# A change to a kernel

A Trainium2 kernel in Tile. Each change is traced through the code before it is run; then its result is given, and at the end why.

## The inputs

From the reference program:

~~~python
D_MODEL = 1024
BATCH = 1
SEQ = 2048
DEPTH = 1
DEC_BATCH = 8
DEC_SEQ = 16
PAST_LEN = 128
CHUNK = 64
GDN_HEADS = 4
GDN_HEAD_DIM = 128
GDN_WIDTH = GDN_HEADS * GDN_HEAD_DIM
SC_WIDTH = D_MODEL - GDN_WIDTH
GDN_CONV = 4
SC_CONV = 3
D_FF = -(-8 * D_MODEL // (3 * 256)) * 256
EPS = 1e-6
OFF_QKV = 3 * GDN_WIDTH
OFF_Z = OFF_QKV + GDN_WIDTH
OFF_B = OFF_Z + GDN_HEADS
OFF_A = OFF_B + GDN_HEADS
OFF_SB = OFF_A + SC_WIDTH
OFF_SC = OFF_SB + SC_WIDTH
IN_DIM = OFF_SC + SC_WIDTH
kernel_name = 'hybrid_gdn_shortconv_stream_step'
_drawn_inputs = setup_inputs
def setup_inputs(seed: int = 0) -> dict:
    key = jax.random.key(seed)
    ks = jax.random.split(key, 24)
    f32 = jnp.float32
    def nrm(k, shape, scale):
        return jax.random.normal(k, shape, f32) * scale
    def gain(k, shape):
        return 1.0 + 0.02 * jax.random.normal(k, shape, f32)
    dt = jnp.exp(jax.random.uniform(ks[9], (DEPTH, GDN_HEADS), f32, np.log(1e-3), np.log(1e-1)))
    return {
        'x_prompt': nrm(ks[0], (BATCH, SEQ, D_MODEL), 1.0),
        'x_sample': nrm(ks[1], (DEC_BATCH, DEC_SEQ, D_MODEL), 1.0),
        'cache_gdn_conv': nrm(ks[2], (DEPTH, DEC_BATCH, GDN_CONV - 1, 3 * GDN_WIDTH), 1.0),
        'state_gdn': nrm(ks[3], (DEPTH, DEC_BATCH, GDN_HEADS, GDN_HEAD_DIM, GDN_HEAD_DIM), 0.05),
        'cache_sc_conv': nrm(ks[4], (DEPTH, DEC_BATCH, SC_CONV - 1, SC_WIDTH), 1.0),
        'norm_mix_pre': gain(ks[5], (DEPTH, D_MODEL)),
        'w_in': nrm(ks[6], (DEPTH, D_MODEL, IN_DIM), D_MODEL ** -0.5),
        'conv_qkv_w': nrm(ks[7], (DEPTH, GDN_CONV, 3 * GDN_WIDTH), GDN_CONV ** -0.5),
        'a_log': jnp.log(jax.random.uniform(ks[8], (DEPTH, GDN_HEADS), f32, 1.0, 16.0)),
        'dt_bias': dt + jnp.log(-jnp.expm1(-dt)),
        'gdn_norm_w': gain(ks[10], (DEPTH, GDN_HEAD_DIM)),
        'conv_sc_w': nrm(ks[11], (DEPTH, SC_CONV, SC_WIDTH), SC_CONV ** -0.5),
        'w_o': nrm(ks[12], (DEPTH, D_MODEL, D_MODEL), D_MODEL ** -0.5),
        'norm_mix_post': gain(ks[13], (DEPTH, D_MODEL)),
        'norm_ffn_pre': gain(ks[14], (DEPTH, D_MODEL)),
        'w_gate': nrm(ks[15], (DEPTH, D_MODEL, D_FF), D_MODEL ** -0.5),
        'w_up': nrm(ks[16], (DEPTH, D_MODEL, D_FF), D_MODEL ** -0.5),
        'w_down': nrm(ks[17], (DEPTH, D_FF, D_MODEL), D_FF ** -0.5),
        'norm_ffn_post': gain(ks[18], (DEPTH, D_MODEL)),
    }
def setup_inputs(seed=0):
    import zlib
    import numpy as np
    out = dict(_drawn_inputs(seed))
    spreads = {}
    factors = {'gdn_norm_w': 5.744, 'norm_mix_post': 3.327, 'norm_ffn_pre': 3.429, 'norm_ffn_post': 5.037}
    for name, (base, spread) in spreads.items():
        noise = np.random.default_rng([zlib.crc32(name.encode()), seed]).standard_normal(out[name].shape)
        drawn = base * np.exp(spread * noise) if base else spread * noise
        out[name] = __import__('jax').numpy.asarray(drawn.astype(out[name].dtype))
    for name, factor in factors.items():
        out[name] = (out[name] * factor).astype(out[name].dtype)
    return out
~~~

## The kernel

This version passes the check below. Parts that the changes do not touch are left out, as marked.

~~~python
from contextlib import ExitStack
import numpy as np
import concourse.bass as bass
import concourse.tile as tile
from concourse import mybir
from concourse._compat import with_exitstack
F32 = mybir.dt.float32
F32R = mybir.dt.float32r
BF16 = mybir.dt.bfloat16
AF = mybir.ActivationFunctionType
ALU = mybir.AluOpType
PSUM = bass.MemoryType.PSUM
DRAM = bass.MemoryType.DRAM
P = 128
D = 1024
KD = D // P
H = 4
DFF = 2816
NF = DFF // P
NT = 17
SAMPLE = 16
NS = 8
LS = 16
EPS = 1e-6
NEG = -1.0e30
GROUPS = [[0, 1, 2], [3, 4, 5, 6], [7, 8, 9, 10], [11, 12, 16], [13, 14, 15]]
PLACE = {t: (gi, i) for gi, g in enumerate(GROUPS) for i, t in enumerate(g)}
MAXT = max(len(g) for g in GROUPS)
W1 = MAXT * P
WF = max(W1, 2 * P + NS * (LS + 3))
RAWG = -1
AX = mybir.AxisListType
# ... lines 33 to 40 stand in the diff
NPD, NPT, NPG = 3, 2, 2
NR, NKV, NACC = 3, 2, 3
XKB = 4
NHX = 2
NWB = 12
NDA = 6
NDR = 4
NWE = 4
NSP = 2
NDQ = 12
NDW = 21
FGROUPS = [list(range(0, 6)), list(range(6, 12)), list(range(12, 17))]
FPLACE = {t: (gi, i) for gi, g in enumerate(FGROUPS) for i, t in enumerate(g)}
FCHUNKS = [range(0, 4), range(4, 8), range(8, 12), range(12, 16), range(16, 22)]
FCH = {f: (ch, kk) for ch, c in enumerate(FCHUNKS) for kk, f in enumerate(c)}
CONSTS = {"ident": (0, 128), "ones": (128, 256), "tri_p": (256, 384), "tri_s": (384, 512),
          "blk_s": (512, 640), "smask": (640, 648), "neg_p": (648, 776), "neg_s": (776, 904)}
NCONST = 1416
def shape_constants():
    c = np.zeros((P, NCONST), np.float32)
    i = np.arange(P)
    c[:, 0:128] = np.eye(P)
    c[:, 128:256] = 1.0
    c[:, 256:384] = i[:, None] <= i[None, :]
    same = (i[:, None] // LS) == (i[None, :] // LS)
    c[:, 384:512] = same & (i[:, None] <= i[None, :])
    c[:, 512:640] = same
    c[:, 648:776] = np.where(c[:, 256:384] > 0, 0.0, NEG)
    c[:, 776:904] = np.where(c[:, 384:512] > 0, 0.0, NEG)
    c[:, 640:648] = (i[:, None] // LS) == np.arange(NS)[None, :]
    e = np.arange(512)[None, :]
    c[:, 904:1416] = e // 16 == 2 * (e % 16) + i[:, None] // 16 % 2
    return c
@with_exitstack
def kernel_body(
    ctx: ExitStack,
    tc: tile.TileContext,
    x,
    xT,
    xs0,
    w_in,
    w_ba,
    w_o,
    w_gu,
    w_dn,
    conv_w,
    sc_w,
    cache_c,
    cache_s,
    state,
    vecs,
    rows_,
    gates,
    gsc,
    consts,
    y,
    conv_p,
    sc_p,
    state_p,
    conv_s,
    sc_s,
    state_s,
):
    nc = tc.nc
    V, A, G, T = nc.vector, nc.scalar, nc.gpsimd, nc.tensor
# ... lines 106 to 115 left out
    x2d = [dram.tile([P, D], F32, name=f"x2d{t}") for t in range(NT)]
# ... lines 117 to 130 left out
    def rstd(small, ss, n, scale, eps, tag):
        m = small.tile([P, n], F32, tag=tag[0] + "m", name=tag + "m")
        V.tensor_scalar(out=m, in0=ss, scalar1=scale, scalar2=eps, op0=ALU.mult, op1=ALU.add)
        r = small.tile([P, n], F32, tag=tag + "r", name=tag + "r")
        G.tensor_tensor(out=r, in0=m, in1=neghalf[:, :n], op=ALU.pow)
        return r
# ... lines 137 to 140 left out
    ps_o, ps_a = ExitStack(), ExitStack()
    ps_p = ctx.enter_context(ExitStack())
    with ExitStack() as ph:
# ... lines 144 to 147 left out
        small = ph.enter_context(tc.tile_pool(name="small", bufs=2))
# ... lines 149 to 162 left out
        inner = ph.enter_context(ExitStack())
# ... lines 164 to 167 left out
        cp = inner.enter_context(tc.tile_pool(name="cp", bufs=2))
# ... lines 169 to 184 left out
        def split(xk, k, c, hi, lo):
# ... lines 186 to 188 left out
            V.scalar_tensor_tensor(l[:, :c], xk[:, :c], g_pre[:, k:k + 1],
                                   h[:, :c].bitcast(F32), op0=ALU.mult, op1=ALU.subtract)
            hi.append(h)
            lo.append(l)
        def x_rows_load(tiles, i, nx):
            if not i:
                nx["ss"] = small.tile([P, 2 * MAXT], F32, tag="xss", name="xss")
            nx["xt"] = []
            for q in range(2):
                xt = cp.tile([P, W1], F32, tag="x", name="xt")
                with tc.issue_after(wloads[-1].ins):
                    nc.sync.dma_start(out=xt, in_=x[tiles[i], :, q * 512:(q + 1) * 512])
                nx["xt"].append(xt)
        def x_rows(i, nx):
            for q, xt in enumerate(nx["xt"]):
                acc = nx["ss"][:, q * MAXT + i:q * MAXT + i + 1]
                with tc.issue_after(mark["A"].ins):
                    A.activation(xt, xt, AF.Square, accum_out=acc)
        def x_spread(tiles, nx):
            n = len(tiles)
            ss = nx["ss"]
            V.tensor_add(ss[:, :n], ss[:, :n], ss[:, MAXT:MAXT + n])
            nx["rb"] = spread(rstd(small, ss[:, :n], n, 1.0 / D, EPS, "x"), n)
            nx["hi"], nx["lo"], nx["xk"] = [], [], []
        def x_load(tiles, k, nx):
            c, (gi, _) = len(tiles) * P, PLACE[tiles[0]]
            xk = xbuf() if k < KD - 2 else cp.tile([P, W1], F32, tag="x", name="xt")
            o = sum(len(g) for g in GROUPS[:gi]) * P
            with tc.issue_after(wloads[-1].ins):
                nc.sync.dma_start(out=xk[:, :c], in_=xT[k, :, o:o + c])
            nx["xk"].append(xk)
        def x_norm(tiles, k, nx):
            c, xk = len(tiles) * P, nx["xk"][k]
            with tc.issue_after(mark["V"].ins):
# ... lines 223 to 227 left out
        def weights(j, gi):
# ... lines 229 to 231 left out
            if not (gi <= late or (gi == RAWG and j % 2)):
                wloads.append(nc.sync.dma_start(out=w2.bitcast(F32), in_=wsplit[j]))
                while stores:
                    stores.pop()()
# ... lines 236 to 243 left out
            wloads.append(wload)
            while stores:
                stores.pop()()
            if gi == late:
                stores.append(lambda: nc.sync.dma_start(out=wsplit[j], in_=w2.bitcast(F32)))
# ... lines 249 to 251 left out
        def fetch():
            if order:
                j, gi = order.pop(0)
                pending.append((j, *weights(j, gi)))
# ... lines 256 to 260 left out
        def taps(acc, raw, w, n):
            for d in range(n - 1):
                r = V.scalar_tensor_tensor(acc, raw(d), w[:, d:d + 1], acc, op0=ALU.mult, op1=ALU.add)
# ... lines 264 to 271 left out
        def conv_qkv(tiles, ci, ps, dst, rb):
# ... lines 273 to 276 left out
            acc = cp.tile([P, WF], F32, tag="acc", name="acc", bufs=NACC)
# ... lines 278 to 288 left out
            if rb is None and npr == n:
                A.activation(acc[:, :f], ps[:, :f], AF.Copy, scale=w[:, 3:4])
            else:
                A.activation(acc[:, :f], R[:, 3:3 + f], AF.Copy, scale=w[:, 3:4])
            mark["V"] = taps(acc[:, :f], lambda d: R[:, d:d + f], w, 4)
            mark["A"] = A.activation(dst[:, :pc], acc[:, :pc], AF.Silu)
            if npr < n:
                A.activation(sl(dst[:, pc:c]), segments(acc, pc, 0, 3 + LS)[:, :, 3:], AF.Silu)
# ... lines 297 to 301 left out
        def sumsq(ps, n, ss, h):
            sq = cp.tile([P, W1], F32, tag="cs", name="sq")
            A.activation(sq[:, :n * P], ps[:, :n * P], AF.Square)
            V.tensor_reduce(out=ss[:, :4 * n].rearrange("p (t h) -> p h t", h=H)[:, h], in_=sq[:, :n * P].rearrange("p (t d) -> p t d", d=P),
                            axis=AX.X, op=ALU.add)
        def sm(nm, w=4 * MAXT):
            return small.tile([P, w], F32, tag=nm, name=nm)
        def finish_block(j, ps, g):
            tiles, n, rb = g["tiles"], g["n"], g["rb"]
            c = n * P
            pc = g["npr"] * P
            kind, h = BLOCKS[j]
            if kind == "k":
                o = gp.tile([P, W1], F32, tag="kT", name="kT", bufs=H)
                conv_qkv(tiles, 4 + h, ps, o, rb)
                g["kT"].append(o)
# ... lines 318 to 322 left out
            if kind == "q":
                o = gp.tile([P, W1], F32, tag="qT", name="qT", bufs=H)
                conv_qkv(tiles, h, ps, o, rb)
                g["qT"].append(o)
# ... lines 327 to 352 left out
            if kind == "H":
                cs = g["cs"]
                g["acc"] = acc = cp.tile([P, WF], F32, tag="acc", name="acc", bufs=NACC)
# ... lines 356 to 366 left out
                mark["A"] = A.activation(acc[:, :f], u[:, 2:2 + f], AF.Copy, scale=w[:, 2:3])
                mark["V"] = taps(acc[:, :f], lambda d: u[:, d:d + f], w, 3)
            if kind == "B":
                acc = g["acc"]
                last = h == 3 and g["gi"] + 1 == len(GROUPS)
                yo = wk.tile([P, W1], F32, tag="ye", name="yo") if last else cp.tile([P, W1], F32, tag="cs", name="yo")
                V.tensor_mul(yo[:, :pc], acc[:, :pc], ps[:, :pc])
                if pc < c:
                    V.tensor_mul(v(yo), segments(acc, pc, 0, 2 + LS)[:, :, 2:], v(ps))
                if rb is not None:
                    V.tensor_mul(yo[:, :c], yo[:, :c], rb[:, :c])
                if last:
                    last_stores.append((mixs[g["gi"]][:, h, :], yo[:, :c]))
# ... lines 380 to 395 left out
        def gate_rates(g):
# ... lines 397 to 408 left out
            V.scalar_tensor_tensor(ab[:, :m], yv[:, :m], -1.0, yv[:, :m], op0=ALU.mult, op1=ALU.max)
# ... lines 410 to 412 left out
            V.scalar_tensor_tensor(cr[:, :m], u[:, :m], -1.0, e[:, :m], op0=ALU.add, op1=ALU.subtract)
# ... lines 414 to 422 left out
        def gate_sums(g):
# ... lines 424 to 440 left out
            with tc.issue_after(A.activation(tl[:, :m], tl[:, :m], AF.Exp).ins):
# ... lines 442 to 458 left out
            grow = dram.tile([4 * MAXT, P], F32, name=f"grow{g['gi']}")
# ... lines 460 to 462 left out
        def decay_mask(g):
            dt, nG = g["dt"], g["nG"]
            with tc.issue_after(mark["V"].ins):
                for i, t in enumerate(g["tiles"]):
                    for h in range(H):
                        V.scalar_tensor_tensor(dt[:, i, h, :], dt[:, i, h, :], nG[:, 4 * i + h:4 * i + h + 1],
                                               neg_s if t == SAMPLE else neg_p, op0=ALU.add, op1=ALU.add)
# ... lines 470 to 473 left out
        def key_norms(g):
            m = 4 * g["n"]
            ssk, c2, rt = g["ssk"], sm("c2"), sm("rt")
            V.tensor_scalar_add(ssk[:, :m], ssk[:, :m], EPS)
# ... lines 478 to 525 left out
        def level_a(g):
# ... lines 527 to 531 left out
            for i in range(npr):
                for h in range(H):
                    q = (4 * i + h) * 32
                    for b in (0, 64):
                        r1, r2 = slice(b, b + 32), slice(b + 32, b + 64)
                        T.matmul(ps[r2, q:q + 32], AU[r1, i, h, r2], td[r1, i, h, :], start=True, stop=True)
# ... lines 538 to 544 left out
        def level_b(g):
            npr, ud, xs = g["npr"], g["ud"], g["xs"]
            ps = bank()
            for i in range(npr):
                for h in range(H):
                    q = (4 * i + h) * 32
                    for b in (0, 64):
                        r1, r2 = slice(b, b + 32), slice(b + 32, b + 64)
                        T.matmul(ps[r2, q:q + 32], ud[r2, i, h, :], xs[r2, i, h, 0:32], start=True, stop=True)
                        T.matmul(ps[r1, q:q + 32], xs[r2, i, h, 0:32], ud[r2, i, h, :], start=True, stop=True)
            p4 = lambda r: ps[r, 0:128 * npr].rearrange("p (t h c) -> p t h c", t=npr, h=H)
            for b in (0, 64):
                r1, r2 = slice(b, b + 32), slice(b + 32, b + 64)
                V.tensor_scalar_mul(U[r1, :npr, :, r2], p4(r1), -1.0)
                if b == 0:
                    V.tensor_scalar_mul(AU[r2, :npr, :, r1], p4(r2), -1.0)
# ... lines 561 to 583 left out
        def out_norm(g, i, o):
            sso = small.tile([P, H], F32, tag="sso", name="sso")
            for h in range(H):
                A.activation(junko, o[:, h, :], AF.Square, accum_out=sso[:, h:h + 1])
            e = small.tile([P, H], F32, tag="sqe", name="sqe")
            V.tensor_scalar(out=e, in0=g["ssq"][:, 4 * i:4 * i + 4], scalar1=EPS, scalar2=P * P * EPS, op0=ALU.add, op1=ALU.mult)
            V.tensor_add(e, e, sso)
            f = rstd(small, e, H, 1.0 / P, 0.0, "of")
            for h in range(H):
                A.activation(o[:, h], o[:, h], AF.Copy, scale=f[:, h:h + 1])
        def out_turn(g, i, o):
# ... lines 595 to 598 left out
            V.scalar_tensor_tensor(ot, h4(ps), g_hd, g["sz"][:, :, i * P:(i + 1) * P], op0=ALU.mult, op1=ALU.mult)
            if i + 1 < g["npr"] or g["gi"] + 1 < len(GROUPS):
                nc.scalar.dma_start(out=mixo[g["tiles"][i]], in_=ot)
            else:
                last_stores.append((mixo[g["tiles"][i]], ot))
# ... lines 604 to 608 left out
        def chunk(g, i):
# ... lines 610 to 615 left out
            for h in range(H):
                q = 4 * i + h
                V.scalar_tensor_tensor(r[:, h], ps[:, h * P:(h + 1) * P], g["neG"][:, q:q + 1], g["vt"][:, h, i],
                                       op0=ALU.mult, op1=ALU.add)
# ... lines 620 to 637 left out
            for h in range(H):
                V.scalar_tensor_tensor(Sn[:, h, :], S[:, h, :], g["eL"][:, 4 * i + h:4 * i + h + 1],
                                       ps[:, h * P:(h + 1) * P], op0=ALU.mult, op1=ALU.add)
# ... lines 641 to 650 left out
        def sample_start(g, i):
# ... lines 652 to 656 left out
            G.tensor_tensor(out=kl, in0=g["kt"][:, :, i, :], in1=bc(g["tl"][:, 4 * i:4 * i + 4]), op=ALU.mult)
# ... lines 658 to 660 left out
        def sample_head(g, i, h):
# ... lines 662 to 674 left out
            V.scalar_tensor_tensor(r[:, h, :], ps[:, :P], smp["neG"][:, h:h + 1], g["vt"][:, h, i, :],
                                   op0=ALU.mult, op1=ALU.add)
# ... lines 677 to 704 left out
        def plan(g, nx, events):
            gi, n, npr = g["gi"], g["n"], g["npr"]
            def at(t, f, *a):
                events.setdefault(t, []).append(lambda: f(*a))
# ... lines 709 to 713 left out
            rates, sums, decay, mask, norms, pairs, load, store, levels, chunks = PLAN[n if gi else 0]
# ... lines 715 to 755 left out
            else:
                at(64, ahead, g)
        def ahead(g):
# ... lines 759 to 771 left out
        region = ph.enter_context(ExitStack())
        region.enter_context(tc.manual_schedule(engines={mybir.EngineType.PE}))
        tiles = GROUPS[0]
# ... lines 775 to 779 left out
        for k in range(KD):
            raw = (U if k < 4 else AU)[:, k % 4].rearrange("p h c -> p (h c)")[:, :c]
            nc.sync.dma_start(out=raw, in_=xs0[k])
            raws.append(raw)
# ... lines 784 to 787 left out
        for k, raw in enumerate(raws):
# ... lines 789 to 793 left out
            else:
                A.activation(sq[:, :c], raw, AF.Square)
                sqs.append(sq)
        for k in range(KD):
            matmuls(firsts[0], pending[0][1:], hi, lo, c, [k])
        fetch()
        for q in range(1, NPD):
            matmuls(firsts[q], pending[q][1:], hi, lo, c, range(KD))
        psn = tbank()
        for k, sq in enumerate(sqs):
            for i in range(n):
                T.matmul(psn[:, 2 * i:2 * i + 1], sq[:, i * P:(i + 1) * P], ones[:, 0:1], start=(k == 0 and i == 0),
                         stop=(k == 3 and i == n - 1), skip_group_check=True)
        rx = rstd(small, psn[:, :2 * n].rearrange("p (t c) -> p t c", c=2)[:, :, 0], n, 1.0 / D, EPS, "x")
        started = mark["hi"].ins
        inputs = ExitStack()
        inputs.enter_context(tc.issue_after(started))
        late()
        cw = gp.tile([P, 12, 4], F32, name="cw")
        scw = gp.tile([P, 4, 3], F32, name="scw")
        nc.scalar.dma_start(out=cw, in_=conv_w)
        nc.scalar.dma_start(out=scw, in_=sc_w)
        cch = gp.tile([P, 12, NS, 3], F32, name="cch")
        sch = gp.tile([P, 4, NS, 2], F32, name="sch")
        nc.scalar.dma_start(out=cch, in_=cache_c)
        nc.scalar.dma_start(out=sch, in_=cache_s)
        hist = gp.tile([P, 12, 3], F32, name="hist")
        shist = gp.tile([P, 4, 2], F32, name="shist")
        G.memset(hist, 0.0)
        G.memset(shist, 0.0)
        al = gp.tile([P, 4], F32, name="al")
        nega = gp.tile([P, 4], F32, name="nega")
        nc.scalar.dma_start(out=al, in_=gates[0].partition_broadcast(P))
        A.activation(nega, al, AF.Exp)
        V.tensor_scalar_mul(nega, nega, -1.0)
        gsct = gp.tile([16, 1], F32, name="gsct")
        nc.scalar.dma_start(out=gsct, in_=gsc)
        gbia = gp.tile([16, 1], F32, name="gbia")
        V.memset(gbia, 0.0)
        nc.scalar.dma_start(out=gbia[4:8, :], in_=gates[1].unsqueeze(1))
        wba_r = gp.tile([P, KD, 8], F32, name="wba_r")
        nc.scalar.dma_start(out=wba_r, in_=w_ba)
        inputs.close()
        wba = gp.tile([P, KD, 16], F32R, name="wba")
        A.copy(wba[:, :, 0:8], wba_r)
        V.tensor_sub(wba[:, :, 8:16], wba_r, wba[:, :, 0:8].bitcast(F32))
        gps = gate_matmuls(hi, lo, n)
        rb = spread(rx, n)
        rb2 = small.tile([P, W1], F32, tag="rb2", name="rb2", bufs=1)
        V.tensor_mul(rb2[:, :c], rb[:, :c], rb[:, :c])
        G.memset(U, 0.0)
        events = {}
        for gi, tiles in enumerate(GROUPS):
            g = new_group(gi, hi, lo, rb)
            if gi == 0:
                g["rb2"] = rb2
            nx = {} if gi + 1 < len(GROUPS) else None
            plan(g, nx, events)
            c = len(tiles) * P
            for slot, j in enumerate(SEQS[gi > 0]):
                jj, *w = pending.pop(0)
                assert jj == j
                early = gi == 0 and slot < NPD
                ps = firsts[slot] if early else psd.tile([P, 512], F32, tag="d", name="dbank")
                for s, ks in enumerate((range(0, 3), range(3, 6), range(6, 8))):
                    if not early:
                        matmuls(ps, w, hi, lo, c, ks)
# ... lines 861 to 867 stand in the diff
                            gate_products(g, gps)
                    for f in events.pop(3 * slot + s, ()):
                        f()
            if nx is not None:
                next_rows(gi + 1, nx)
                hi, lo, rb = nx["hi"], nx["lo"], None
            events = {t - 3 * len(BLOCKS): f for t, f in events.items()}
            if SAMPLE in tiles:
                nc.scalar.dma_start(out=conv_s, in_=cch)
                nc.scalar.dma_start(out=sc_s, in_=sch)
        for t in sorted(events):
            for f in events[t]:
                f()
        region.close()
        nc.scalar.dma_start(out=state_p, in_=now["S"])
        nc.scalar.dma_start(out=conv_p, in_=hist)
        nc.scalar.dma_start(out=sc_p, in_=shist)
        inner.close()
        op = ps_o.enter_context(tc.tile_pool(name="op", bufs=1, reuse_waits="tile", side="right"))
        oa = ps_a.enter_context(tc.tile_pool(name="oa", bufs=1, reuse_waits="tile", side="right"))
        pft = ps_p.enter_context(tc.tile_pool(name="pft", bufs=3, space=PSUM, reuse_waits="tile"))
        gpost = op.tile([P, D], F32, name="gpost")
        ojunk = op.tile([P, 512], BF16, name="ojunk")
        spare = [op.tile([P, D], F32, tag="hx", name="hx"), op.tile([P, KD, P], F32, tag="ht", name="ht"),
                 oa.tile([P, KD, P], F32, tag="mr", name="mr")]
        wo = {k: [oa.tile([P, D], F32R, name=f"{nm}{k}") for nm in ("woh", "wol")] for k in reversed(range(KD))}
        woh, wol = ([wo[k][q] for k in range(KD)] for q in range(2))
        ready_m = []
        def mix_split(v):
            mh = oa.tile([P, KD // 2, P], F32R, tag="mh", name="mh", bufs=3)
            ml = oa.tile([P, KD // 2, P], F32R, tag="ml", name="ml", bufs=3)
            A.copy(mh, v)
            V.tensor_sub(ml, v, mh.bitcast(F32))
            return mh, ml
        for k in range(KD):
            wh, wl = wo[k]
            if k < len(early_w):
                for q, v in enumerate(early_w[k]):
                    a, b = (h4(w[:, 512 * q:512 * q + 512]) for w in (wh, wl))
                    A.copy(a, v)
                    V.tensor_sub(b, v, a.bitcast(F32))
            else:
                wr = op.tile([P, D], F32, tag="xo", name="wor", bufs=2)
                nc.sync.dma_start(out=wr, in_=w_o[k])
                A.copy(wh, wr)
                V.tensor_sub(wl, wr, wh.bitcast(F32))
            if k < 2:
                ready_m.append(mix_split(early_m[k]))
# ... lines 916 to 922 stand in the diff
                nc.sync.dma_start(out=mr[0], in_=mixo[t])
                gi, i = PLACE[t]
# ... lines 925 to 930 stand in the diff
                for j in range(4):
                    k = 4 * kh + j
                    for ci, (m_, w_) in enumerate(((mh, woh), (mh, wol), (ml, woh))):
                        for n in range(2):
                            T.matmul(pss[n], m_[:, j, :], w_[k][:, n * 512:(n + 1) * 512],
                                     start=(k == 0 and ci == 0), stop=(k == KD - 1 and ci == 2))
            ss = op.tile([P, 4], F32, tag="oss", name="oss", bufs=2)
            for n in range(2):
                A.activation(ojunk, pss[n], AF.Square, accum_out=ss[:, n:n + 1])
            V.tensor_add(ss[:, 0:1], ss[:, 0:1], ss[:, 1:2])
            r = rstd(op, ss[:, 0:1], 1, 1.0 / D, EPS, "ox")
            for n in range(2):
                c = slice(n * 512, (n + 1) * 512)
                V.scalar_tensor_tensor(pss[n], pss[n], r, gpost[:, c], op0=ALU.mult, op1=ALU.mult)
                V.tensor_add(xt[:, c], xt[:, c], pss[n])
            nc.scalar.dma_start(out=x2d[t], in_=xt)
            for n in range(2):
                A.activation(ojunk, xt[:, n * 512:(n + 1) * 512], AF.Square, accum_out=ss[:, 2 + n:3 + n])
            V.tensor_add(ss[:, 2:3], ss[:, 2:3], ss[:, 3:4])
            r = rstd(op, ss[:, 2:3], 1, 1.0 / D, EPS, "oy")
            hx = op.tile([P, D], F32, tag="hx", name="hx") if t else spare[0]
            V.tensor_scalar_mul(hx, xt, r)
            ht = op.tile([P, KD, P], F32, tag="ht", name="ht") if t else spare[1]
            for n in range(2):
                ps = pft.tile([P, 512], F32, tag="t", name="ftbank")
                for q in range(4):
                    k = 4 * n + q
                    T.transpose(ps[:, q * P:(q + 1) * P], hx[:, k * P:(k + 1) * P], ident)
                V.tensor_mul(ht[:, 4 * n:4 * n + 4, :], ps.rearrange("p (k c) -> p k c", k=4),
                             g_ffn[:, 4 * n:4 * n + 4].unsqueeze(2).broadcast_to([P, 4, P]))
            gi, i = FPLACE[t]
# ... lines 962 to 967 stand in the diff
        nbank[0] += 1
        pool, tag = (psd, "d") if i < NPD else (pst, "t") if i < NPD + NPT else (pft, "t")
        return pool.tile([P, 512], F32, tag=tag, name="fbank")
    dring, dprep, cast, wl = {}, [], [], []
    def down_chunk(ch):
        c = len(FCHUNKS[ch]) // 2
        def load(q):
            r = []
            for f in (FCHUNKS[ch][2 * q], FCHUNKS[ch][2 * q + 1]):
                t = dr.tile([P, D], F32, tag="dr", name="dr", bufs=4)
                with tc.issue_after(wl[0].ins) if not dring else ExitStack():
                    nc.sync.dma_start(out=t, in_=w_dn[f])
                r += [t[:, :512], t[:, 512:]]
            return r
        def part(i, q):
            b11, b12, b21, b22 = raw[q]
            if i == 1:
                V.tensor_sub(b11, b12, b11)
            elif i == 2:
                V.tensor_sub(b12, b22, b12)
            elif i == 3:
                V.tensor_sub(b11, b22, b11)
            elif i == 5:
                V.tensor_sub(b11, b11, b21)
            v = (b11, b11, b12, b11, b21, b11, b22)[i]
            n = len(dring)
            m = n % NDW
            pool, b = (dr, NDR) if m < NDR else (da, NDQ) if m < NDR + NDQ else (dn, NDW - NDR - NDQ)
            w = pool.tile([P, 2, 512], F32R, tag="dw", name="dw", bufs=b)
            with tc.issue_after(cast[0].ins) if cast else ExitStack():
                A.copy(w[:, 0], v)
            e = V if n % 3 == 2 else G
            e.tensor_tensor(out=w[:, 1], in0=v, in1=w[:, 0].bitcast(F32), op=ALU.subtract)
            dring[ch, i, q] = w
        raw = {}
        for lo in range(0, c, 2):
            qs = range(lo, min(lo + 2, c))
            for q in qs:
                raw[q] = load(q)
                yield
            for i in range(7):
                for q in qs:
                    part(i, q)
                    yield
    def prep_step(n):
        for _ in range(n):
            if dprep:
                try:
                    next(dprep[0])
                except StopIteration:
                    dprep.pop(0)
    dorder = range(len(FCHUNKS))
    late = ctx.enter_context(ExitStack())
    KH = KD // 2
    PARTS = ("B11", "T3", "T1", "T2", "B21", "T4", "B22")
    HW = max(len(g) for g in FGROUPS) * P // 2
    with ExitStack() as ph:
        fp = ph.enter_context(tc.tile_pool(name="fp", bufs=1, reuse_waits="tile"))
        def ffn_load(gi, fs):
            hw = len(FGROUPS[gi]) * P // 2
            for k in range(KD):
                h = fs.tile([P, 2 * HW], F32, tag="h", name="fh", bufs=KD)
# ... lines 1030 to 1034 left out
        def ffn_sums(gi, hs, fs):
            hw = len(FGROUPS[gi]) * P // 2
            t3, t2 = [], []
            for k in range(KH):
                b11, b12, b21, b22 = blocks(gi, hs, k)
                t3.append(fs.tile([P, HW], F32, tag="t3", name="ft3", bufs=KH)[:, :hw])
                V.tensor_sub(t3[k], b22, b12)
                V.tensor_sub(b12, b12, b11)
                if gi:
                    t2.append(fs.tile([P, HW], F32, tag="t2", name="ft2", bufs=KH)[:, :hw])
                    V.tensor_sub(t2[k], b22, b12)
                else:
                    t2.append(b12)
            return t3, t2
        def ffn_prep(gi, hs, sums):
# ... lines 1050 to 1052 left out
            for nm in PARTS:
                for k in range(KH):
# ... lines 1055 to 1065 left out
                    X[nm][0].append(h)
                    X[nm][1].append(l)
                yield X
        with tc.tile_pool(name="fs", bufs=1, reuse_waits="tile") as fs:
            hs = list(ffn_load(0, fs))
            prep = ffn_prep(0, hs, ffn_sums(0, hs, fs))
            for t in range(O_SPLIT, O_SPLIT + len(PARTS)):
                hid = next(prep)
                o_tile(t)
# ... lines 1075 to 1080 left out
        def gu_weights(gi, f):
            pool = fb if (gi * NF + f) % 2 else fe
            rg = pool.tile([P, D], F32, tag="rg", name="rg")
            ru = pool.tile([P, D], F32, tag="ru", name="ru")
# ... lines 1085 to 1113 left out
        def ffetch(n=7):
            if n == 7 and not forder:
                return
            if not fpend or len(fpend[-1][2]) == 7:
                gi, f = forder.pop(0)
                fpend.append((gi, f, [], gu_weights(gi, f)))
            for _ in range(n):
                fpend[-1][2].append(next(fpend[-1][3]))
# ... lines 1122 to 1138 left out
        for t in range(O_SPLIT + len(PARTS), NT):
            if t == NT - 1:
                ffetch(NWE)
            o_tile(t)
# ... lines 1143 to 1145 left out
        side = ExitStack()
        fd = side.enter_context(tc.tile_pool(name="fd", bufs=1, reuse_waits="tile", side="right"))
        ffetch(7 - NWE)
        def gate_up(gi, f, X, banks):
            n = len(FGROUPS[gi])
            hw = n * P // 2
            g_, f_, W, _ = fpend.pop(0)
# ... lines 1153 to 1166 left out
            (V if gi else G).tensor_tensor(out=s7, in0=s7, in1=s5, op=ALU.add)
# ... lines 1168 to 1171 left out
            (V if gi else G).tensor_tensor(out=s7, in0=s7, in1=u2, op=ALU.add)
# ... lines 1173 to 1201 left out
        held, first_parts = {}, []
        for gi in range(len(FGROUPS)):
# ... lines 1204 to 1207 left out
            for f in range(NF):
                gate_up(gi, f, hid, gu_start(gi, f, hid))
                if gi + 1 < len(FGROUPS):
                    if 4 <= f < 4 + KD:
                        with tc.issue_after(wl[0].ins):
                            hs.append(next(hload))
                    if f == NF - 6:
                        t3 = ffn_sums(gi + 1, hs, fd)
                elif f == 10:
                    side.close()
                    dr = late.enter_context(tc.tile_pool(name="dr", bufs=1, reuse_waits="tile", side="right"))
                    c = len(FCHUNKS[0]) // 2
                    a = dr.tile([P, 2, c * P], F32, name="ar0")
                    with tc.issue_after(wl[0].ins):
                        nc.sync.dma_start(out=a, in_=partd[0][0][0, :, 0:2].rearrange("p i q c -> p i (q c)"))
                    first_parts = [dr.tile([P, 2, c * P], F32R, name=f"as0{i}") for i in range(2)]
                    for i, b in enumerate(first_parts):
                        A.copy(b[:, 0], a[:, i])
                        V.tensor_sub(b[:, 1], a[:, i], b[:, 0].bitcast(F32))
                    dprep += [down_chunk(ch) for ch in dorder]
                    prep_step(2)
                elif 10 < f <= 10 + NDR:
                    prep_step(1)
    with ExitStack() as ph:
        da = ph.enter_context(tc.tile_pool(name="da", bufs=1, reuse_waits="tile"))
        dn = ph.enter_context(tc.tile_pool(name="dn", bufs=1, reuse_waits="tile"))
        MC = max(len(c) for c in FCHUNKS)
        def acc_add(dst, ps, eng=V):
            if eng is V:
                V.tensor_add(dst, dst, ps)
            else:
                G.tensor_tensor(out=dst, in0=dst, in1=ps, op=ALU.add)
        def rows(u):
            gi, j = u
            g, hw = FGROUPS[gi][0] * P, len(FGROUPS[gi]) * P // 2
            n = P if j < len(FGROUPS[gi]) // 2 else 64
            return [(g + j * P, n), (g + hw + j * P, n)]
        yr = y.rearrange("t p d -> (t p) d")
        def load_x2(xt, p0, r0, n):
            while n:
                t, o = divmod(r0, P)
                m = min(n, P - o)
                nc.sync.dma_start(out=xt[p0:p0 + m], in_=x2d[t][o:o + m])
                p0, r0, n = p0 + m, r0 + m, n - m
        def split(v, e, first=False):
            n = v.shape[-1]
            a = da.tile([P, 2, MC * P // 2], F32R, tag="as", name="as", bufs=NDA)
            ins = A.copy(a[:, 0, :n], v)
            if first:
                cast[:] = [ins]
            e.tensor_tensor(out=a[:, 1, :n], in0=v, in1=a[:, 0, :n].bitcast(F32), op=ALU.subtract)
            return a
        def load_parts(src, lo, hi):
            n = src.shape[-2] * P
            a = da.tile([P, 4, MC * P // 2], F32, tag="ar", name="ar", bufs=3)
            nc.sync.dma_start(out=a[:, :hi - lo, :n], in_=src[:, lo:hi].rearrange("p i q c -> p i (q c)"))
            return [a[:, i, :n] for i in range(hi - lo)]
        def product(ps, ch, a, i, start):
            c = len(FCHUNKS[ch]) // 2
            while (ch, i, c - 1) not in dring:
                prep_step(1)
            for q in range(c):
                w = dring[ch, i, q]
# ... lines 1271 to 1295 stand in the diff
            else:
                acc_add(dst, ps)
        def down_pair(ch, u, last):
            gi, j = u
            c = len(FCHUNKS[ch]) // 2
            end = ch == len(FCHUNKS) - 1
            src = partd[gi][ch][j]
            ready = first_parts if (ch, u) == (0, pairs[0]) else []
            parts = (ready or load_parts(src, 0, 2)) + load_parts(src, 2, 4) + load_parts(src, 4, 7)
            if u not in acc:
                acc[u] = dn.tile([P, 4, 512], F32, name=f"acc{gi}_{j}")
            a1, a3, a2, a4 = (acc[u][:, i] for i in range(4))
            b1, b2, b3, b4 = (fbank() for _ in range(4))
            for i, (b, mid, dst) in enumerate(((b1, True, a4), (b2, True, a4), (b3, True, a4), (b4, True, a4),
                                               (b1, False, a1), (b2, False, a2), (b3, False, a3))):
                product(b, ch, ready[i] if i < len(ready) else split(parts[i], V if i in ((0,) if end else (0, 3)) else G, bool(ready)), i, mid)
                if dst is a4 and i:
                    acc_add(a4, b)
                else:
                    evac(dst, b, ch)
                if last:
                    prep_step(c)
            cast.clear()
            if end:
                V.tensor_sub(a2, a4, a2)
# ... lines 1321 to 1327 stand in the diff
            if u not in acc:
                acc[u] = dn.tile([P, 2, 512], F32, name="accs")
            c1, c2 = acc[u][:, 0], acc[u][:, 1]
            b1, b2 = fbank(), fbank()
            a1, a2 = split(a1, V), split(a2, V)
            product(b1, ch, a1, 0, True)
            product(b2, ch, a1, 1, True)
            evac(c2, b1, ch)
            product(b1, ch, a2, 4, False)
            product(b2, ch, a2, 6, False)
            end = ch == len(FCHUNKS) - 1
            with tc.high_priority() if end else ExitStack():
                evac(c1, b1, ch)
                acc_add(c2, b2)
            if end:
                r1, r2 = rows(u)
# ... lines 1344 to 1350 stand in the diff
                gpo = dn.tile([P, D], F32, name="gpo")
                nc.sync.dma_start(out=gpo, in_=rows_[1].partition_broadcast(P))
                junk = dn.tile([P, 512], BF16, name="junkd")
            spare = 0 if end else NDW - 7 * (len(chunk) // 2) + 2
            for k, u in enumerate(pairs):
                down_pair(ch, u, k == len(pairs) - 1)
                if k == 0 and not end:
                    down_single(ch, single)
                elif 2 <= k <= 6:
                    prep_step(spare * (k - 1) // 5 - spare * (k - 2) // 5)
            if end:
                down_single(ch, single)
def pack(i):
    f = {k: np.asarray(v) for k, v in i.items()}
    a = {}
    a["x"] = np.concatenate([f["x_prompt"].reshape(16, P, D), f["x_sample"].reshape(1, P, D)])
    xt = a["x"].reshape(NT * P, D).T.reshape(KD, P, NT * P)
    a["xT"] = np.concatenate([xt[:, :, t * P:(t + 1) * P] for g in GROUPS for t in g], axis=2)
    a["xs0"] = a["xT"][:, :, :len(GROUPS[0]) * P]
    w = f["w_in"][0]
    off = {"q": 0, "k": 512, "v": 1024, "z": 1536, "B": 2056, "C": 2568, "H": 3080}
    order = [("k", h) for h in range(4)] + [("v", h) for h in range(4)] + [("q", h) for h in range(4)]
    order += [("z", h) for h in range(4)]
    for b in range(4):
        order += [("C", b), ("H", b), ("B", b)]
    a["w_in"] = np.stack([w[:, off[c] + P * b:off[c] + P * (b + 1)].reshape(KD, P, P).transpose(1, 0, 2) for c, b in order])
    a["w_ba"] = w[:, 2048:2056].reshape(KD, P, 8).transpose(1, 0, 2)
    a["w_o"] = f["w_o"][0].reshape(KD, P, D)
    gu = np.stack([f["w_gate"][0], f["w_up"][0]])
    a["w_gu"] = gu.reshape(2, KD, P, NF, P).transpose(3, 0, 2, 1, 4)
    a["w_dn"] = f["w_down"][0].reshape(NF, P, D)
    a["conv_w"] = f["conv_qkv_w"][0].reshape(4, 12, P).transpose(2, 1, 0)
    a["sc_w"] = f["conv_sc_w"][0].reshape(3, 4, P).transpose(2, 1, 0)
    a["cache_c"] = f["cache_gdn_conv"][0].reshape(NS, 3, 12, P).transpose(3, 2, 0, 1)
    a["cache_s"] = f["cache_sc_conv"][0].reshape(NS, 2, 4, P).transpose(3, 2, 0, 1)
    a["state"] = f["state_gdn"][0]
    a["vecs"] = np.concatenate([f["norm_mix_pre"][0].reshape(KD, P).T, f["norm_ffn_pre"][0].reshape(KD, P).T,
                                f["gdn_norm_w"][0].reshape(1, P).T], axis=1)
    a["rows"] = np.concatenate([f["norm_mix_post"], f["norm_ffn_post"]])
    a["gates"] = np.concatenate([f["a_log"], f["dt_bias"]])
    a["gsc"] = np.array(([-1.0] * 4 + [1.0] * 4) * 2, np.float32).reshape(16, 1)
    a["consts"] = shape_constants()
    return {k: np.ascontiguousarray(v) for k, v in a.items()}
_OUTS = [("y", (NT, P, D)), ("conv_p", (P, 12, 3)), ("sc_p", (P, 4, 2)), ("state_p", (P, H, P)),
         ("conv_s", (P, 12, NS, 3)), ("sc_s", (P, 4, NS, 2)), ("state_s", (NS, H, P, P))]
def kernel(**inputs):
    import concourse.bacc as bacc
    from concourse.bass_utils import run_bass_kernel_spmd
    nc = bacc.Bacc("TRN2", target_bir_lowering=False, num_devices=1, dynamic_dma_scratch_size=1024)
    arrays, args = {}, []
    for name, a in pack(inputs).items():
        arrays[f"in_{name}"] = a
        args.append(nc.dram_tensor(f"in_{name}", a.shape, mybir.dt.from_np(a.dtype), kind="ExternalInput").ap())
    for name, shape in _OUTS:
        args.append(nc.dram_tensor(f"out_{name}", shape, F32, kind="ExternalOutput").ap())
    with tile.TileContext(nc, schedule_with_timeline_sim=TLS) as tc:
        kernel_body(tc, *args)
    r = run_bass_kernel_spmd(nc, [arrays], core_ids=[0])
    o = {name: np.asarray(r.results[0][f"out_{name}"]) for name, _ in _OUTS}
    return (
        o["y"][:16].reshape(1, 2048, D),
        o["y"][16].reshape(8, 16, D),
# ... lines 1413 to 1419 left out
~~~

## The check

Each version is built for the chip and then run in the instruction-level simulator with its race detector on. The run must end, and the outputs must be finite and agree with the reference within bounds. A version can fail by a data race, a semaphore race, a deadlock, NaN or inf, wrong values, a read of memory that it has not written, or a refusal by the build. The simulator fills memory that was never written with NaN and refuses most reads of bytes that still belong to an earlier tile. Tile gives a tile its slot at its first write; tiles of one tag take their slots in the order in which the code first writes them, while other ready work may be reordered; a deadlock over slots is found when the kernel is built.

## Change 1, to the kernel above

~~~diff
--- before.py
+++ after.py
@@ -33,8 +33,8 @@
 BLOCKS = [(kind, h) for kind in "kvqz" for h in range(H)] + [(kind, b) for b in range(4) for kind in "CHB"]
 SEQS = ([0, 12, 1, 13, 2, 14, 3, 15, 8, 16, 9, 17, 10, 18, 11, 19, 4, 20, 5, 21, 6, 7, *range(22, 28)],
         [*range(0, 4), *range(8, 12), *range(12, 16), *range(4, 8), *range(16, 28)])
-PLAN = {0: (13, 18, 20, 26, 30, 32, 36, 50, (53, 56, 58, 60), 70),
-        3: (6, 12, 15, 22, 17, 27, 31, 47, (51, 54, 56, 58), 61),
+PLAN = {0: (13, 18, 20, 26, 34, 35, 39, 53, (64, 67, 69, 71), 73),
+        3: (6, 12, 15, 22, 17, 27, 31, 47, (51, 54, 57, 59), 61),
         4: (6, 12, 15, 20, 17, 24, 29, 42, (45, 48, 50, 52), 55)}
 TLS = True
 O_SPLIT = 8
@@ -861,7 +861,7 @@
                     if s == 2:
                         later = finish_block(j, ps, g)
                         if later:
-                            wait = 6 if gi else 7 if BLOCKS[j][0] == "v" else 10
+                            wait = 10 - n if gi else 7 if BLOCKS[j][0] == "v" else 13
                             events.setdefault(3 * slot + wait, []).insert(0, later)
                         fetch()
                         if gi == 0 and slot == 0:
@@ -916,7 +916,8 @@
         for a, b in last_stores:
             nc.sync.dma_start(out=a, in_=b)
         nc.sync.dma_start(out=gpost, in_=rows_[0].partition_broadcast(P))
-        def o_tile(t):
+        def o_load(t):
+            mr = None
             if t:
                 m = oa.tile([P, KD, P], F32, tag="mr", name="mr") if t > 1 else spare[2]
                 mr = m[:, 0:4], m[:, 4:8]
@@ -925,6 +926,10 @@
                 nc.sync.dma_start(out=mr[1], in_=mixs[gi][:, :, i * P:(i + 1) * P])
             xt = op.tile([P, D], F32, tag="xo", name="xo", bufs=2)
             nc.sync.dma_start(out=xt, in_=x[t])
+            return mr, xt
+        ahead = []
+        def o_tile(t):
+            mr, xt = ahead.pop() if ahead else o_load(t)
             pss = [psd.tile([P, 512], F32, tag="d", name="dbank"), tbank()]
             for kh in range(2):
                 mh, ml = mix_split(mr[kh]) if t else ready_m[kh]
@@ -962,6 +967,7 @@
             nc.scalar.dma_start(out=hTd[gi][:, :, i * P:(i + 1) * P], in_=ht)
         for t in range(O_SPLIT):
             o_tile(t)
+        ahead.append(o_load(O_SPLIT))
     nbank = [0]
     def fbank():
         i = nbank[0] % 8
@@ -1271,25 +1277,31 @@
                 for ci, (x_, y_) in enumerate(((0, 0), (0, 1), (1, 0))):
                     T.matmul(ps, a[:, x_, q * P:(q + 1) * P], w[:, y_], start=(start and q == 0 and ci == 0),
                              stop=(q == c - 1 and ci == 2), skip_group_check=True)
-        def finish(v, places, tail=False):
+        def finish(v, places, tail=False, hold=False):
             xt = dr.tile([P, D], F32, tag="dr", name="xr", bufs=4)
             for p0, (r0, n) in places:
                 load_x2(xt, p0, r0, n)
             ss = dn.tile([P, 2], F32, tag="ss2", name="fss2", bufs=2)
             for h in range(2):
-                if h and tail:
-                    V.scalar_tensor_tensor(junk, v[:, h], 1.0, v[:, h], op0=ALU.mult, op1=ALU.mult, accum_out=ss[:, h:h + 1])
-                else:
-                    A.activation(junk, v[:, h], AF.Square, accum_out=ss[:, h:h + 1])
+                A.activation(junk, v[:, h], AF.Square, accum_out=ss[:, h:h + 1])
             V.tensor_add(ss[:, 0:1], ss[:, 0:1], ss[:, 1:2])
             r = rstd(dn, ss[:, 0:1], 1, 1.0 / D, EPS, "f2")
             for h in range(2):
-                V.tensor_mul(v[:, h], v[:, h], gpo[:, 512 * h:512 * h + 512])
-            for h in range(2):
+                ins = V.tensor_mul(v[:, h], v[:, h], gpo[:, 512 * h:512 * h + 512])
+            def rest(h):
                 c = slice(512 * h, 512 * h + 512)
-                V.scalar_tensor_tensor(xt[:, c], v[:, h], r, xt[:, c], op0=ALU.mult, op1=ALU.add)
+                ins = V.scalar_tensor_tensor(xt[:, c], v[:, h], r, xt[:, c], op0=ALU.mult, op1=ALU.add)
                 for p0, (r0, n) in places:
                     (nc.sync if h else nc.scalar).dma_start(out=yr[r0:r0 + n, c], in_=xt[p0:p0 + n, c])
+                return ins
+            if hold:
+                held_rows.append(rest)
+                return
+            for h in range(2):
+                if tail:
+                    with tc.issue_after(ins.ins):
+                        held_rows[0](h)
+                ins = rest(h)
         def evac(dst, ps, ch):
             if ch == 0:
                 A.copy(dst, ps)
@@ -1321,7 +1333,7 @@
                 V.tensor_sub(a3, a4, a3)
                 r1, r2 = rows(u)
                 finish(acc[u][:, 0:2], [(0, r1)])
-                finish(acc[u][:, 2:4], [(0, r2)])
+                finish(acc[u][:, 2:4], [(0, r2)], hold=last)
         def down_single(ch, u):
             src = lastd[ch]
             a1, a2 = load_parts(src, 0, 2)
@@ -1344,7 +1356,7 @@
                 finish(acc[u], [(0, r1), (64, r2)], True)
         pairs = [(gi, j) for gi, g in enumerate(FGROUPS) for j in range(len(g) // 2)]
         single = (len(FGROUPS) - 1, len(FGROUPS[-1]) // 2)
-        acc = {}
+        acc, held_rows = {}, []
         for ch, chunk in enumerate(FCHUNKS):
             end = ch == len(FCHUNKS) - 1
             if ch == 1:
~~~

### Trace

1. Hunks in order.
 - `PLAN` keys 0 and 3: event times only, for group 0 and for three-tile groups.
 - `wait`: 10 - n for later groups, 13 instead of 10 for non-v blocks of group 0; this moves the `later` callbacks.
 - `o_tile` is split into `o_load` (tags "mr" in `oa`, "xo" in `op`) and the rest; `ahead = []` is a new name in the body.
 - `ahead.append(o_load(O_SPLIT))` loads tile 8 before the first phase ends.
 - `finish` gains `hold`; the second half of the tail's sum of squares moves from V to A; the final multiply-add and stores become `rest(h)`, touching "dr" (4 slots), "ss2" (2), "fm" and "f2r" in `dn`.
 - `down_pair` holds the last pair's second half in the final chunk.
 - `held_rows` is created beside `acc`.

2. PLAN and wait. There are 28 blocks, so 84 ticks per group; `events.pop(3 * slot + s, ())` takes each tick, and leftovers move by `{t - 3 * len(BLOCKS): f ...}`. New group 0 times end at 73, at least in their base value, and levels 64, 67, 69, 71 keep their order below 73. For key 3, 51, 54, 57, 59 stay below 61. With `wait` = 13, the last q block of group 0, at slot 14, gives 42 + 13 = 55, still inside group 0. For n = 4 the wait is still 6; for n = 3 it is 7. Since a callback's tick is always later than the current 3 * slot + 2, none is skipped. The bodies of `plan` and the `later` callbacks are largely left out, so whether a held buffer's life now crosses another's first write cannot be settled from the printed lines; it stays open.

3. Does `ahead = []` break `def ahead(g)`? Both are the same variable of `kernel_body`. `at(64, ahead, g)` evaluates the function when `plan` runs, and the lambda keeps it as `f`. All plans and the flush `for t in sorted(events)` come before `region.close()`, which precedes the rebinding. Nothing printed afterwards calls the function. Closed.

4. `o_load(8)`. Tile 7 is the last one in the first loop. "mr" has one slot; tile 8's DMA waits for the two `mix_split(mr[kh])` calls of tile 7. "xo" has two slots; tile 8 takes the slot of tile 6. Does some wait point back at work after it? The releases need only `o_tile(7)` and `o_tile(6)`, whose instructions do not use anything of the `fp` phase. The `ffn_load` DMAs may sit behind on the sync queue, but they are not needed by tiles 6 and 7. `o_tile(8)` then takes `ahead.pop()`; tile 9 finds the list empty and loads itself. First-write order of "mr" and "xo" stays 7, 8, 9. For t = 0, `mr = None` is returned and `ready_m[kh]` is used. The pools `op` and `oa` live in `ps_o` and `ps_a`, not in `ph`. Closed.

5. `finish` without hold or tail. `rest` closes over its own call's `xt`, `v`, `r`, `places`; `for h in range(2)` calls it twice, giving the former instructions. The tail's A `activation` with `accum_out` is the form h = 0 already has: SBUF in, BF16 `junk` out. Legal and written before read.

6. Which call is held? `FGROUPS` sizes 6, 6, 5 give `pairs` of 3 + 3 + 2 = 8, the last u = (2, 1). In chunk 4, `end` is true and `last` is true at k = 7, so `finish(acc[u][:, 2:4], [(0, r2)], hold=last)` appends one `rest`. Then `down_single(ch, single)` with single = (2, 2) calls `finish(..., True)`, and `held_rows[0]` exists. The name is bound before any call. No index fault.

7. Lifetimes of what the held closure keeps. It keeps `xt` (tag "dr", 4 slots), `v` (an `acc` tile with its own name) and `r`. For `xt`: the single's `xr` takes another of four slots, so the held one need not be freed. `acc2_1` and `accs` are separate tags. `ss` has two slots, and its last reader is the `rstd` multiply, which is not held. `r` remains.

8. How many slots does `r` have? `rstd(dn, ss[:, 0:1], 1, 1.0 / D, EPS, "f2")` runs `small.tile([P, n], F32, tag=tag + "r", name=tag + "r")` with `small` = `dn`; no `bufs` is given, and `dn` is opened with `bufs=1`. So tag "f2r" has exactly one slot. Call the held pair's tile r_old and the single's r_new. r_new's first write is `G.tensor_tensor(out=r, ..., op=ALU.pow)` in the single's `finish`, and it needs the slot, hence the release of r_old, which depends on all accessors of r_old: the pow, held `rest(0)` and held `rest(1)`.

9. Could the held readers simply be scheduled first, since other ready work may be reordered? Trace the tail loop.
 - h = 0: `ins` is the last `V.tensor_mul(v[:, h], v[:, h], gpo...)` of the single, which does not read `r`. Held `rest(0)` is ordered after it on V. It can run: it needs r_old, xt_old and that multiply. So no stop yet.
 - Then `ins = rest(0)`, the single's own `V.scalar_tensor_tensor(xt[:, c], v[:, h], r, ...)`, which reads r_new.
 - h = 1: `with tc.issue_after(ins.ins): held_rows[0](1)`. The block's V instruction, held `rest(1)`, gets an edge to the single's `rest(0)`.

 The chain is then: held `rest(1)` after single `rest(0)`; single `rest(0)` after the pow that writes r_new; that pow after the release of r_old; the release after held `rest(1)`. This is a closed cycle.

10. Is any link soft? The edge is on the same engine, V, for both instructions, so it applies; it carries no semaphore but still orders the schedule. The scalar operand r makes each multiply-add an accessor of its `r`. `rest(1)` of the held closure does read r_old, because `def rest` takes `r` from its own call. The slot count is explicit in `bufs=1`. No line gives "f2r" a second buffer, whereas "ss2" and "xr" carry explicit counts. Without the edge the reorder would escape; with it no order exists.

11. Remaining place: the earlier seven pairs and the first half of the last pair call `rest` inside `finish`, so each r is read out before the next `rstd`; no cycle there. The stores write disjoint rows, r2 of (2, 1) against the rows of (2, 2).

12. Weighing. The loads ahead and the `finish` split are clean; the shifted plan is open in unprinted lines. The cycle over the single "f2r" slot follows from printed lines for every schedule, since it comprises slot release, data and the `issue_after` edge. The forecast is that scheduling cannot place the single's pow and the build reports a deadlock over slots before anything runs.

Verdict before the run: it deadlocks (chance of passing: 4 in 100).

### Result

The version deadlocked.

~~~text
DeadlockException: Deadlock detected!
Tile f2r_24900 (needed by I-24901, InstTensorTensor from kernel.py::135) is waiting for a slot of tag 'f2r' (without tag= or offset=, a tile's tag is its name) of pool 'dn' (bufs=1); all of that tag's slots are held by f2r_24838.
If the tiles on a line above must be live at the same time, raise bufs= for their tag or give some of them another tag.
  line 1418, in kernel: with tile.TileContext(nc, schedule_with_timeline_sim=TLS) as tc:
~~~

## Trying a fix

Steps 8 to 10 found this fault. In the message, f2r_24838 is the held pair's `r`, f2r_24900 is the single's, and I-24901 is the `pow` from `rstd`, denied the only slot of tag 'f2r' in pool 'dn' (bufs=1). The two scales must be live together, so the held one needs a slot of its own.

~~~diff
--- before.py
+++ after.py
@@ -1286,5 +1286,5 @@
                 A.activation(junk, v[:, h], AF.Square, accum_out=ss[:, h:h + 1])
             V.tensor_add(ss[:, 0:1], ss[:, 0:1], ss[:, 1:2])
-            r = rstd(dn, ss[:, 0:1], 1, 1.0 / D, EPS, "f2")
+            r = rstd(dn, ss[:, 0:1], 1, 1.0 / D, EPS, "fh" if hold else "f2")
             for h in range(2):
                 ins = V.tensor_mul(v[:, h], v[:, h], gpo[:, 512 * h:512 * h + 512])
~~~

The held scale now lives under tag "fhr", so the single's `pow` waits only for earlier, finished users of "f2r", and the `issue_after` chain stays acyclic. Tag "fm" stays shared; its last reader is the held `pow`, which is not deferred. "dr" and "ss2" have slots enough. The new [P, 1] tile costs little, but SBUF looks nearly full. The shifted `PLAN` and `wait`, partly unprinted, could still hide a fault; both risks seem small. Chance of passing: 86 in 100.

The patched version passed the check.

The run confirms that a second tag for the held scale lets the build order the whole kernel, and that the extra tile fits in SBUF; the patched version was not run on a chip. The patch cures the fault: both scales are live at once, and the held rows and the `issue_after` edge stay. It gives up one small [P, 1] tile of space. No other printed place needs the same mend.

## Why change 1 failed

The deciding rule is that a slot is released only after all accessors of its tile. It comes from how Tile hands out slots: when the tag has only one slot, the new tile's first write waits for that release, and an ordering edge that puts a reader of the old tile behind a reader of the new one then leaves no order at all.

In the passing kernel above, each `finish` read `r` to the end before the next `rstd`, so one slot was enough.

On a chip. The build stops while the instructions are being ordered, so no program exists and nothing reaches a chip.

The trace in hindsight. Step 1 calls `ahead` a new name although `def ahead(g)` already binds it in the same body, which step 3 puts right. Steps 8 and 9 hold; the message confirms the slot and the waiting pow, though it names neither the edge nor the held reader. The counts hold on recounting: 8 pairs, held pair (2, 1), single (2, 2), 28 blocks and 84 ticks, rows from 1984 to 2111 against 1792 to 1855 and 2112 to 2175.

Step 2 stopped at left-out lines about the shifted plan. The patched version keeps those times and passes, which settles that doubt for the simulator. Step 10's remark that "Without the edge the reorder would escape" was not run.

To carry over. When a change postpones the last reads of a tile past a later allocation of the same tag, count that tag's slots, including tags made inside a helper such as `rstd`. Then check whether any dependency or ordering edge puts the postponed reads behind the first write or a later user of the new tile.
